# A change to a kernel

A Trainium2 kernel in Tile. Each change is traced through the code before it is run; then its result is given, and at the end why.

## The inputs

From the reference program:

~~~python
D_MODEL = 1024
BATCH = 1
SEQ = 1024
DEPTH = 2
MEM_LEN = 256
N_MIXERS = 4
GROUP_WIDTH = D_MODEL // N_MIXERS
HEAD_DIM = 64
GROUP_HEADS = GROUP_WIDTH // HEAD_DIM
Q_BLOCK = 128
RET_CHUNK = 128
RET_THETA = 10000.0
CONV_WIDTH = 4
LRU_C = 8.0
RWKV_W_RANK = 64
RWKV_A_RANK = 64
RWKV_V_RANK = 32
RWKV_G_RANK = 128
RWKV_GN_EPS = 64e-5
XATTN_HEADS = 4
XATTN_HEAD_DIM = D_MODEL // XATTN_HEADS
D_FF = 4 * D_MODEL
NORM_EPS = 1e-6
FOX_WIDTH = 3 * GROUP_WIDTH + GROUP_HEADS
LRU_WIDTH = 2 * GROUP_WIDTH
RWKV_WIDTH = 3 * GROUP_WIDTH + RWKV_W_RANK + RWKV_A_RANK + RWKV_G_RANK
RET_WIDTH = 4 * GROUP_WIDTH
FOX_OFF = 0
LRU_OFF = FOX_OFF + FOX_WIDTH
RWKV_OFF = LRU_OFF + LRU_WIDTH
RET_OFF = RWKV_OFF + RWKV_WIDTH
IN_WIDTH = RET_OFF + RET_WIDTH
kernel_name = 'hybrid_parallel_heads_decoder'
F32 = jnp.float32
~~~

The reference program's inputs, by name, type and shape:

~~~text
x: float32 [1, 1024, 1024]
mem: float32 [1, 256, 1024]
norm_mix_pre: float32 [2, 1024]
norm_mix_post: float32 [2, 1024]
norm_xa_pre: float32 [2, 1024]
norm_xa_post: float32 [2, 1024]
norm_mem: float32 [2, 1024]
norm_mlp_pre: float32 [2, 1024]
norm_mlp_post: float32 [2, 1024]
w_in: float32 [2, 1024, 3332]
w_out: float32 [2, 1024, 1024]
fox_f_bias: float32 [2, 4]
lru_conv_w: float32 [2, 4, 256]
lru_conv_b: float32 [2, 256]
lru_ra_w: float32 [2, 4, 64, 64]
lru_ra_b: float32 [2, 256]
lru_ri_w: float32 [2, 4, 64, 64]
lru_ri_b: float32 [2, 256]
lru_lambda: float32 [2, 256]
rwkv_mu: float32 [2, 1024]
rwkv_w0: float32 [2, 256]
rwkv_w2: float32 [2, 64, 256]
rwkv_a0: float32 [2, 256]
rwkv_a2: float32 [2, 64, 256]
rwkv_g2: float32 [2, 128, 256]
rwkv_k_k: float32 [2, 256]
rwkv_k_a: float32 [2, 256]
rwkv_r_k: float32 [2, 4, 64]
rwkv_gn_w: float32 [2, 256]
rwkv_gn_b: float32 [2, 256]
rwkv_v0: float32 [1, 256]
rwkv_v1: float32 [1, 256, 32]
rwkv_v2: float32 [1, 32, 256]
ret_gn_w: float32 [2, 256]
xa_wq: float32 [2, 1024, 1024]
xa_wk: float32 [2, 1024, 1024]
xa_wv: float32 [2, 1024, 1024]
xa_wo: float32 [2, 1024, 1024]
mlp_w1: float32 [2, 1024, 4096]
mlp_w2: float32 [2, 4096, 1024]
~~~

## The kernel

This version passes the check below. Parts that the changes do not touch are left out, as marked.

~~~python
from contextlib import ExitStack
import concourse.bass as bass
import concourse.tile as tile
from concourse import mybir
F32 = mybir.dt.float32
F32R = mybir.dt.float32r
BF16 = mybir.dt.bfloat16
AF = mybir.ActivationFunctionType
ALU = mybir.AluOpType
AX = mybir.AxisListType
PSUM = bass.MemoryType.PSUM
DRAM = bass.MemoryType.DRAM
D = 1024
S = 1024
MEM = 256
L = 2
G = 256
FF = 4096
EPS = 1e-6
GN_EPS = 64e-5
NT = S // 128
PP = {}
LAG = 2
N0, N1, LRU_N, RET0 = 3, 3, 3, 20
def _pp_layout():
    off = 0
    for name, n in (
        ("mu", 8), ("w0", 2), ("a0", 2), ("k_k", 2), ("k_a", 2), ("r_k", 2), ("v0", 2),
        ("conv_w", 8), ("conv_b", 2), ("ra_b", 2), ("ri_b", 2), ("lam", 2), ("ret_w", 2),
        ("gn_w", 4), ("gn_b", 4), ("f_b", 4),
    ):
        PP[name] = (off, n)
        off += n
    return off
NPP = _pp_layout()
def seq(*gens):
    for g in gens:
        yield from g
def alternate(*gens):
    gens = list(gens)
    while gens:
        gens = [g for g in gens if next(g, gens) is not gens]
        yield
class Kern:
    def __init__(self, ctx, tc, I, out):
        self.tc = tc
        self.nc = tc.nc
        self.I = I
        self.out = out
        pool = lambda name, **kw: ctx.enter_context(tc.tile_pool(name=name, **kw))
        self.cst = pool("cst", bufs=1)
        self.sm = pool("sm", bufs=2)
        self.big = pool("big", bufs=1)
        self.ps = pool("ps", bufs=1, space=PSUM)
        self.dr = pool("dr", bufs=1, space=DRAM)
        self.n = 0
        self.regctx = None
        self.nb = {"h": 16, "r": 16, "wr": 2, "wh": 5, "wl": 5, "x": 2, "xs": 2, "g": 2}
        self.npb = {"d": 2, "u": 4, "r": 2}
    def nm(self, s):
        self.n += 1
        return f"{s}_{self.n}"
    def open_region(self, name):
        if self.regctx is not None:
            self.regctx.close()
        self.regctx = ExitStack()
        self.reg = self.regctx.enter_context(self.tc.tile_pool(name=self.nm("reg" + name), bufs=1, reuse_waits="tile"))
    def slot(self, tag, shape=(128, 1024), dtype=F32, name="t"):
        return (self.reg if tag == "r" else self.big).tile(list(shape), dtype, name=self.nm(name), tag=tag, bufs=self.nb[tag])
    def psum(self, tag, shape=(128, 512), name="p"):
        full = self.ps.tile([128, 512], F32, name=self.nm(name), tag="ps_" + tag, bufs=self.npb[tag])
        n = 1
        for s in shape[1:]:
            n *= s
        ap = full[0:shape[0], 0:n]
        if len(shape) == 3:
            ap = ap.rearrange("p (a b) -> p a b", a=shape[1])
        elif len(shape) == 4:
            ap = ap.rearrange("p (a b c) -> p a b c", a=shape[1], b=shape[2])
        return ap
    def small(self, shape, tag, bufs=2):
        return self.sm.tile(list(shape), F32, name=self.nm(tag), tag=tag, bufs=bufs)
    def dram(self, shape, name):
        return self.dr.tile(list(shape), F32, name=self.nm(name), tag=self.nm("d" + name))
    def dma(self, out, in_):
        return self.nc.sync.dma_start(out, in_)
    def consts(self):
        nc = self.nc
        self.ident = self.cst.tile([128, 128], F32, name="ident")
        self.dma(self.ident, self.I["ident"])
        self.identb = self.cst.tile([128, 128], BF16, name="identb")
# ... lines 92 to 94 left out
        self.cmaskb = self.cst.tile([128, 128], BF16, name="cmaskb")
        nc.vector.tensor_copy(self.cmaskb, cm)
        self.neghalf = self.cst.tile([128, 16], F32, name="neghalf")
        nc.vector.memset(self.neghalf, -0.5)
        self.pp = self.cst.tile([128, L, NPP], F32, name="pp")
        self.dma(self.pp, self.I["pp"].rearrange("l p n -> p l n"))
        self.pd = self.cst.tile([128, L, 24], F32, name="pd")
        pp, pd = self.pp, self.pd
        def col(name):
            o, n = PP[name]
            return pp[:, :, o:o + n]
        for i, name in enumerate(("w0", "a0", "v0", "ra_b", "ri_b", "ret_w")):
            nc.vector.tensor_scalar(pd[:, :, 2 * i:2 * i + 2], col(name), 0.5, None, ALU.mult)
        nc.vector.tensor_scalar(pd[:, :, 12:14], col("k_a"), -1.0, 1.0, ALU.mult, ALU.add)
# ... lines 109 to 111 left out
        nc.scalar.activation(t, lam, AF.Abs)
        nc.scalar.activation(t, t, AF.Exp, scale=-1.0)
        nc.scalar.activation(t, t, AF.Ln, bias=1.0)
        m = self.small([128, L, 2], "lam1", 1)
# ... lines 116 to 118 left out
    def par(self, l, name, i, rows=slice(0, 128)):
        o, n = PP[name]
        return self.pp[rows, l, o + i:o + i + 1]
    def half(self, l, name, i):
        o = 2 * ("w0", "a0", "v0", "ra_b", "ri_b", "ret_w").index(name)
        return self.pd[:, l, o + i:o + i + 1]
    def split(self, h, lo, src):
        self.nc.scalar.copy(h, src)
        self.nc.vector.tensor_tensor(lo, src, h, ALU.subtract)
    def wunit(self, src, n=1024, tags=("wh", "wl")):
        raw = self.slot("wr", name="wraw")
        self.dma(raw[:, 0:n], src)
        h = self.slot(tags[0], dtype=F32R, name="wh")
        lo = self.slot(tags[1], dtype=F32R, name="wl")
        self.split(h[:, 0:n], lo[:, 0:n], raw[:, 0:n])
        return h, lo
    def mm3(self, ps, wh, wl, xh, xl, first, last):
        mm = self.nc.tensor.matmul
        mm(ps, wh, xl, start=first, stop=False)
        mm(ps, wh, xh, start=False, stop=False)
        mm(ps, wl, xh, start=False, stop=last)
    def dense_fm_y(self, units, hT, evac, ahead=3, paired=0):
        units = list(units)
        n = len(units) - paired
        ws = [self.wunit(u) for _, u in units[0:ahead]]
        for i, half in [(i, h) for i in range(n) for h in (0, 1)] + [(i, h) for h in (0, 1) for i in range(n, n + paired)]:
            if half == 0 and i + ahead < len(units):
                ws.append(self.wunit(units[i + ahead][1]))
            wh, wl = (w.rearrange("p (k c) -> p k c", k=8) for w in ws[i])
            ps = self.psum("d")
            for k in range(8):
                xh, xl = hT[half][k // 2]
                self.mm3(ps, wh[:, k], wl[:, k], xh[:, k % 2], xl[:, k % 2], k == 0, k == 7)
                if k < 7:
                    yield
            evac(units[i][0], half, ps)
            yield
    def mm3m(self, ps, xh, xl, wh, wl, first, last):
        mm = self.nc.tensor.matmul
        mm(ps, xl, wh, start=first, stop=False)
        mm(ps, xh, wh, start=False, stop=False)
        mm(ps, xh, wl, start=False, stop=last)
    def dense_fm(self, units, hT, evac, group=4, halves=(0, 1), ws=None):
        units = list(units)
        for g0 in range(0, len(units), group):
            if ws is None or g0:
                ws = [self.wunit(u) for _, u in units[g0:g0 + group]]
            for half in halves:
                for j, (m, _) in enumerate(units[g0:g0 + group]):
                    wh, wl = (w.rearrange("p (k c) -> p k c", k=8) for w in ws[j])
                    ps = self.psum("d")
                    for k in range(8):
                        xh, xl = hT[half][k // 2]
                        self.mm3(ps, wh[:, k], wl[:, k], xh[:, k % 2], xl[:, k % 2], k == 0, k == 7)
                    evac(m, half, ps)
        return ws
    def rstd(self, ss, n, eps, k=1, ph=""):
        nc = self.nc
        t = self.small([128, max(k, 1)], "rs0" + ph, 3)
        nc.gpsimd.tensor_scalar(t[:, 0:k], ss, 1.0 / n, eps, ALU.mult, ALU.add)
        r = self.small([128, max(k, 1)], "rs1" + ph, 3)
        nc.gpsimd.tensor_tensor(r[:, 0:k], t[:, 0:k], self.neghalf[:, 0:k], ALU.pow)
        return r[:, 0:k]
    def gain(self, l, i):
        g = self.slot("g", name="gain")
        self.dma(g, self.I["gains"][l, i:i + 1, :].partition_broadcast(128))
        return g
    def new_hT(self, tag):
        r = []
        for half in range(2):
            r.append([
                tuple(self.slot(tag, (128, 2, 512), F32R, name="hT") for _ in range(2))
                for _ in range(4)
            ])
        return r
    def hT_half(self, tag):
        return [
            tuple(self.slot(tag, (128, 2, 512), F32R, name="hT") for _ in range(2))
            for _ in range(4)
        ]
    def scaled(self, x, g):
        nc = self.nc
        xs = self.slot("xs", name="xsn")
        ss = self.small([128, 1], "ssn", 3)
        nc.scalar.activation(xs, x, AF.Square, accum_out=ss)
        r = self.rstd(ss, D, EPS)
        nc.vector.scalar_tensor_tensor(xs, x, r, g, ALU.mult, ALU.mult)
        return xs
    def turn(self, xs, dst, c0, pst="u"):
        nc = self.nc
        for b in range(2):
            pt = self.psum(pst, (128, 4, 128), "pt")
            for j in range(4):
                k = 4 * b + j
                nc.tensor.transpose(pt[:, j, :], xs[:, k * 128:(k + 1) * 128], self.ident)
            for j in range(2):
                h, lo = dst(2 * b + j)
                self.split(h[:, :, c0:c0 + 128], lo[:, :, c0:c0 + 128], pt[:, 2 * j:2 * j + 2, :])
    def pre_norm(self, x, g, dst, c0):
        self.turn(self.scaled(x, g), dst, c0)
    def post_norm(self, ya, yb, x, g, pst="u"):
        nc = self.nc
        V = nc.vector
# ... lines 222 to 228 left out
        for y, sl in ((ya, slice(0, 512)), (yb, slice(512, 1024))):
            V.tensor_tensor(y, y, g[:, sl], ALU.mult)
            V.scalar_tensor_tensor(x[:, sl], y, r, x[:, sl], ALU.mult, ALU.add)
    def turn_late(self, late, dst, tag, pst="u"):
        xs, tt = late.pop(0)
        half, c0 = tt // 4, (tt % 4) * 128
        if tt % 4 == 0:
            dst[half] = self.hT_half(tag)
        self.turn(xs, lambda kp: dst[half][kp], c0, pst)
    def load_x(self, xd, tt):
        x = self.slot("x", name="x")
        self.dma(x, xd[tt])
        return x
    def out_proj(self, w, src, gpost, gpre, xin, xout, tw, tag, dst):
        ws = [[], []]
        def weights(n):
            for kp in range(4):
                u = self.wunit(w[n, kp], tags=("wh", "wl") if n == 0 else (tw, tw))
                ws[n].append(tuple(t.rearrange("p (k c) -> p k c", k=2) for t in u))
        weights(0)
        gp = gn = None
        late = []
        for half in range(2):
            ops, y0 = [], []
            for n in range(2):
                for j in range(4):
                    tt = 4 * half + j
                    if n == 0:
# ... lines 257 to 261 left out
                        self.split(mh, ml, raw)
                        ops.append((mh, ml))
                    elif ws[1] == []:
                        weights(1)
                        gp = self.gain(*gpost)
                        gn = self.gain(*gpre)
                    mh, ml = ops[j]
                    ps = self.psum("d" if n else "u")
                    for k in range(8):
                        wh, wl = ws[n][k // 2]
                        self.mm3m(ps, mh[:, k], ml[:, k], wh[:, k % 2], wl[:, k % 2], k == 0, k == 7)
                        if k < 7:
                            yield
                    if n == 0:
                        y0.append(ps)
                    else:
                        x = self.load_x(xin, tt)
                        self.post_norm(y0[j], ps, x, gp, "r")
                        self.dma(xout[tt], x)
                        late.append((self.scaled(x, gn), tt))
                    if len(late) > 2 or late and n == 0:
                        self.turn_late(late, dst, tag, "r")
                    yield
        while late:
            self.turn_late(late, dst, tag, "r")
    def first_norm(self):
        gn = self.gain(0, 0)
        xin = self.xd[0]
        dst = [None, None]
        for tt in range(NT):
            half, c0 = tt // 4, (tt % 4) * 128
            if tt % 4 == 0:
                dst[half] = self.hT_half("h")
            x = self.load_x(xin, tt)
            self.pre_norm(x, gn, lambda kp: dst[half][kp], c0)
        return dst
    def spill(self, dst, half, ps, st, scale=1.0):
        nc = self.nc
        if half == 0:
            st[0] = self.slot("xs", name="spl")
        nc.scalar.activation(st[0][:, 512 * half:512 * half + 512], ps, AF.Copy, scale=scale)
        if half == 1:
            self.dma(dst, st[0])
    def w_in_fm(self, l, units, hT, dsts, scale=1.0):
        nc = self.nc
        W = self.I["w_fm"]
        def evac(m, half, ps):
            st = self.slot("xs", (128, 512), name="spl")
            nc.scalar.activation(st, ps, AF.Copy, scale=scale)
            self.dma(dsts[m][:, 512 * half:512 * half + 512], st)
        yield from self.dense_fm_y([(i, W[l, m]) for i, m in enumerate(units)], hT, evac)
    def w_in_tm(self, hT, w, dst):
        nc = self.nc
        ws = [self.wunit(w[kp]) for kp in range(4)]
        ws = [tuple(t.rearrange("p (k c) -> p k c", k=2) for t in u) for u in ws]
        for tt in range(NT):
            half, c0 = tt // 4, (tt % 4) * 128
            ps = self.psum("d")
            for k in range(8):
                xh, xl = hT[half][k // 2]
                wh, wl = ws[k // 2]
                self.mm3m(ps, xh[:, k % 2, c0:c0 + 128], xl[:, k % 2, c0:c0 + 128], wh[:, k % 2], wl[:, k % 2],
                          k == 0, k == 7)
                if k < 7:
                    yield
            st = self.slot("xs", (128, 512), name="spt")
            nc.scalar.copy(st, ps)
            self.dma(dst[tt], st)
            yield
    def w_in_vf(self, l, hT, dst):
        nc = self.nc
        W = self.I["w_vf"]
        ws = []
        for k0, n in ((0, 3), (3, 3), (6, 2)):
            h, lo = self.wunit(W[l, :, k0 * 260:(k0 + n) * 260], n * 260)
            for j in range(n):
                ws.append((h[:, j * 260:(j + 1) * 260], lo[:, j * 260:(j + 1) * 260]))
        for tt in range(NT):
            half, c0 = tt // 4, (tt % 4) * 128
            ps = self.psum("d", (128, 260))
            for k in range(8):
                xh, xl = hT[half][k // 2]
                wh, wl = ws[k]
                self.mm3m(ps, xh[:, k % 2, c0:c0 + 128], xl[:, k % 2, c0:c0 + 128], wh, wl, k == 0, k == 7)
                if k % 2:
                    yield
            st = self.slot("xs", (128, 260), name="spt")
            nc.scalar.copy(st, ps)
            self.dma(dst[tt], st)
            yield
    def q(self, shape=(128, 2, 256), name="rq", dtype=F32):
        return self.reg.tile(list(shape), dtype, name=self.nm(name), tag="q", bufs=32)
    def rwkv_setup(self, l, proj, vout, vfirst, mixd):
        st = dict(l=l, proj=proj, vout=vout, vfirst=vfirst, mixd=mixd)
        halo = self.small([128, 8, 1], f"halo{l}", 1)
        self.nc.vector.memset(halo, 0.0)
        M = self.small([128, 2, 64], "M", 2)
        self.nc.vector.memset(M, 0.0)
        c = self.q((128, 512), "rwc")
        self.dma(c, self.I["rwkc"][:, 0:512])
        sc = self.q((128, 288), "rws")
        self.dma(sc, self.I["rwkc"][:, 512:800])
        w = self.q((128, 512), "rww")
        self.dma(w, self.I["rw_w"][l, :, 0:512])
        st.update(halo=halo, M=M, msk=c[:, 0:128], bon=c[:, 128:256],
                  sel=c[0:4, 256:512].rearrange("p (a b) -> p a b", a=2), scm=sc[:, 0:256], m16=sc[:, 256:288],
                  w2a2=w[:, 0:256], g2=w[:, 256:512])
        if l > 0:
            v = self.q((128, 320), "rwv")
            self.dma(v, self.I["rw_w"][l, :, 512:832])
            st.update(v1=v[:, 0:64].rearrange("p (a b) -> p a b", a=2), v2=v[0:32, 64:320])
        return st
    def rwkv_prep(self, st, qr, o):
        nc = self.nc
        V, A, P, T = nc.vector, nc.scalar, nc.gpsimd, nc.tensor
# ... lines 377 to 381 left out
        R = self.q
        BON = st["bon"]
        o["qr"] = qr
        def shifted(i, E):
# ... lines 386 to 389 left out
            for ct in range(2):
                A.activation(d[:, ct], raw[:, ct], AF.Copy, scale=self.pd[:, l, 16 + 2 * i + ct:17 + 2 * i + ct])
                A.activation(raw[:, ct], raw[:, ct], AF.Copy, scale=self.par(l, "mu", 2 * i + ct))
            E.tensor_tensor(d[:, :, 1:256], d[:, :, 1:256], raw[:, :, 0:255], ALU.add)
            hl = halo[:, 2 * i:2 * i + 2, :]
# ... lines 395 to 399 left out
        A.activation(wg[0:64, 0], wg[0:64, 0], AF.Tanh)
        A.activation(wg[:, 1], wg[:, 1], AF.Tanh, scale=0.5)
        V.tensor_scalar(wg[:, 1], wg[:, 1], 0.5, 0.5, ALU.mult, ALU.add)
        k = shifted(1, V)
# ... lines 404 to 407 left out
        for ct in range(2):
            T.matmul(pu[:, ct], st["w2a2"][0:64, ct * 128:ct * 128 + 128], wg[0:64, 0], start=True, stop=True)
            A.activation(ld[:, ct], pu[:, ct], AF.Tanh, bias=self.half(l, "w0", ct), scale=0.5)
        c1 = -0.5 * float(2.718281828459045 ** -0.5)
        V.tensor_scalar(c2(ld), c2(ld), c1, c1, ALU.mult, ALU.add)
# ... lines 413 to 415 left out
        A.activation(c2(Pt), c2(cum), AF.Exp)
        A.activation(c2(cum), c2(cum), AF.Exp, scale=-1.0)
        Pinv = cum
        pend = self.small([128, 2, 4], "pend", 3)
# ... lines 420 to 424 left out
        for ct in range(2):
            T.matmul(pu[:, ct], st["w2a2"][64:128, ct * 128:ct * 128 + 128], wg[64:128, 0], start=True, stop=True)
            A.activation(a[:, ct], pu[:, ct], AF.Tanh, bias=self.half(l, "a0", ct), scale=0.5)
        V.tensor_scalar(c2(a), c2(a), 0.5, 0.5, ALU.mult, ALU.add)
        yield
# ... lines 430 to 436 left out
        for ct in range(2):
            A.activation(kk2[:, ct], k[:, ct], AF.Square, scale=self.par(l, "k_k", ct))
        yield
        pss = self.psum("u", (128, 2, 4))
# ... lines 441 to 466 left out
        AR = [R((128, 4, 2, 64), name="AR") for _ in range(2)]
        BK = [R((128, 4, 2, 64), name="BK") for _ in range(2)]
        V.tensor_tensor(c2(a), c2(kn), c2(a), ALU.mult)
        for ct in range(2):
            V.scalar_tensor_tensor(AR[ct][:, :, 0, 1:64], ch(Pt[:, ct])[:, :, 0:63], -1.0, ch(kn[:, ct])[:, :, 1:64],
                                   ALU.mult, ALU.mult)
            A.activation(AR[ct][:, :, 0, 0:1], ch(kn[:, ct])[:, :, 0:1], AF.Copy, scale=-1.0)
            for h in range(2):
                rs = slice(64 * h, 64 * h + 64)
# ... lines 476 to 501 left out
        X = [R((128, 4, 128), name="X") for _ in range(2)]
# ... lines 503 to 541 left out
    def rwkv_solve(self, st, o):
        nc = self.nc
        V, A, P, T = nc.vector, nc.scalar, nc.gpsimd, nc.tensor
        R = self.q
        Aa, td, qr = o["Aa"], o["td"], o["qr"]
        B = R((32, 2, 16, 16), name="Tb")
# ... lines 548 to 550 left out
        W = [R((128, 2, 2, 2, 64), name="W") for _ in range(2)]
# ... lines 552 to 650 left out
    def rwkv_chain(self, st, o):
        nc = self.nc
        V, A, P, T = nc.vector, nc.scalar, nc.gpsimd, nc.tensor
        AR, Ar, X, Rs, W, AkV, pend = (o[n] for n in ("AR", "Ar", "X", "Rs", "W", "AkV", "pend"))
        M = st["M"]
        heads = [(ct, h, slice(64 * h, 64 * h + 64)) for ct in range(2) for h in range(2)]
        for c in range(4):
# ... lines 658 to 661 left out
            MP = self.small([128, 2, 64], "MP", 1)
            P.tensor_tensor(MP, M, pend[:, :, c:c + 1].to_broadcast([128, 2, 64]), ALU.mult)
            Z = self.small([128, 2, 64], "Z", 2)
# ... lines 665 to 683 left out
            M = st["M"] = Mn
            yield
    def rwkv_out(self, st, o):
        nc = self.nc
        V, A, P, T = nc.vector, nc.scalar, nc.gpsimd, nc.tensor
        l, qr = st["l"], o["qr"]
        c2 = lambda ap: ap.rearrange("p a b -> p (a b)")
        Y = o["AkV"]
# ... lines 692 to 717 left out
    def lru(self, l, proj, mixd):
        nc = self.nc
        V, A, P, T = nc.vector, nc.scalar, nc.gpsimd, nc.tensor
        wt = self.small([128, 2, 2, 64], "lrw", 1)
        self.dma(wt.rearrange("p a b c -> p (a b c)"), self.I["lru_w"][l])
        for ct in range(2):
            xb = self.slot("x", name="lxb")
            self.dma(xb, proj[ct])
            xc = self.slot("x", name="lxc")
            th = self.slot("g", name="lth")
            ti = self.slot("g", name="lti")
            cw = lambda j: self.par(l, "conv_w", 2 * j + ct)
            V.tensor_scalar(xc, xb, cw(3), self.par(l, "conv_b", ct), ALU.mult, ALU.add)
            for j in range(3):
                s = 3 - j
                V.scalar_tensor_tensor(xc[:, s:S], xb[:, 0:S - s], cw(j), xc[:, s:S], ALU.mult, ALU.add)
                yield
            yb = xb
            self.dma(yb, proj[2 + ct])
            for half in range(2):
                sl = slice(512 * half, 512 * half + 512)
                for gate, dst, b in ((0, th, "ra_b"), (1, ti, "ri_b")):
                    pg = self.psum("u")
                    for h in range(2):
                        rs = slice(64 * h, 64 * h + 64)
                        T.matmul(pg[rs], wt[rs, gate, ct], xc[rs, sl], start=True, stop=True)
                    A.activation(dst[:, sl], pg, AF.Tanh, bias=self.half(l, b, ct), scale=0.5)
                    yield
            m2 = self.pd[:, l, 14 + ct:15 + ct]
            A.activation(th, th, AF.Tanh, bias=m2, scale=m2)
            V.scalar_tensor_tensor(ti, ti, 1.0, xc, ALU.add, ALU.mult)
            yield
            rc = xc
            yield
            V.tensor_scalar(rc, th, 1.0, None, ALU.add)
            for qd in range(4):
                V.reciprocal(rc[:, 256 * qd:256 * qd + 256], rc[:, 256 * qd:256 * qd + 256])
            A.activation(th, th, AF.Sqrt)
            yield
            P.tensor_tensor(th, th, rc, ALU.mult)
            P.tensor_tensor(ti, ti, th, ALU.mult)
            yield
            V.tensor_scalar(rc, rc, 2.0, -1.0, ALU.mult, ALU.add)
            hs = th
            yield
            V.tensor_tensor_scan(hs, rc, ti, 0.0, ALU.mult, ALU.add)
            gq = ti
            yield
            A.activation(gq, yb, AF.Square)
            V.tensor_scalar(gq, gq, 0.044715, 1.0, ALU.mult, ALU.add)
            P.tensor_tensor(gq, gq, yb, ALU.mult)
            yield
            A.activation(gq, gq, AF.Tanh, scale=0.7978845608028654)
            yield
            V.scalar_tensor_tensor(gq, gq, 1.0, yb, ALU.add, ALU.mult)
            V.scalar_tensor_tensor(hs, hs, 0.5, gq, ALU.mult, ALU.mult)
            self.dma(mixd[1][ct], hs)
            yield
    def ret(self, l, tmq, tmv, mixd):
        nc = self.nc
        V, A, P, T = nc.vector, nc.scalar, nc.gpsimd, nc.tensor
        H = lambda shape=(128, 512), name="re": self.q(shape, name)
# ... lines 780 to 793 left out
        def rotate(tt):
# ... lines 795 to 807 left out
            P.tensor_tensor(hd(kz), hd(x[:, 256:512]), zeta.unsqueeze(2).to_broadcast([128, 4, 64]), ALU.mult)
            A.activation(sg, g, AF.Tanh, scale=0.5)
            V.scalar_tensor_tensor(sg, sg, 1.0, g, ALU.add, ALU.mult)
            pt = self.psum("r", (128, 4, 128))
# ... lines 812 to 845 left out
                                               ALU.mult, ALU.add)
            A.copy(xs[:, 256:512], po)
            A.activation(xs[:, 0:256], po, AF.Square)
            yield
        def finish(tt, x, vg, xc, xs, qk):
            if tt % 4 == 0:
                out[0] = [H((128, 512), name="ost") for _ in range(2)]
            ost = out[0]
            y, sg = xs[:, 256:512], xc[:, 256:512]
            ss = self.small([128, 4], "ress", 2)
            V.tensor_reduce(ss, hd(xs[:, 0:256]), AX.X, ALU.add)
            r = self.rstd(ss, 64, EPS, 4, "t")
            V.tensor_tensor(hd(y), hd(y), r.unsqueeze(2).to_broadcast([128, 4, 64]), ALU.mult)
            P.tensor_tensor(y, y, sg, ALU.mult)
            py = self.psum("r", (128, 2, 128))
            for ct in range(2):
                T.transpose(py[:, ct], y[:, 128 * ct:128 * ct + 128], self.ident)
                A.activation(ost[ct][:, (tt % 4) * 128:(tt % 4) * 128 + 128], py[:, ct], AF.Copy,
                             scale=self.half(l, "ret_w", ct))
            if tt % 4 == 3:
                t0 = 512 * (tt // 4)
                for ct in range(2):
                    self.dma(mixd[3][ct][:, t0:t0 + 512], ost[ct])
        st = {}
        for tt in range(NT + 2):
            if tt < NT:
                st[tt] = rotate(tt)
                yield
            if 0 <= tt - 1 < NT:
                yield from retain(tt - 1, *st[tt - 1])
            if tt >= 2:
                finish(tt - 2, *st.pop(tt - 2))
                yield
    def fox_gates(self, l, vfd):
        nc = self.nc
        V, A, P, T = nc.vector, nc.scalar, nc.gpsimd, nc.tensor
        f = self.small([128, 8, 4], "fz", 1)
        for tt in range(NT):
            self.dma(f[:, tt], vfd[tt][:, 256:260])
        o, _ = PP["f_b"]
        V.tensor_tensor(f, f, self.pp[:, l, o:o + 4].unsqueeze(1).to_broadcast([128, 8, 4]), ALU.add)
        e = self.small([128, 8, 4], "fe", 1)
        A.activation(e, f, AF.Abs)
        A.activation(e, e, AF.Exp, scale=-1.0)
        A.activation(e, e, AF.Ln, bias=1.0)
        V.tensor_scalar(f, f, 0.0, None, ALU.min)
        V.tensor_tensor(f, f, e, ALU.subtract)
        lf = self.slot("x", (4, 1024), name="lf")
        for b in range(2):
            pf = self.psum("u", (4, 512))
            for j in range(4):
                T.transpose(pf[:, 128 * j:128 * j + 128], f[:, 4 * b + j], self.ident)
            A.copy(lf[:, 512 * b:512 * b + 512], pf)
        one = self.small([4, 1], "fone", 1)
        P.memset(one, 1.0)
        cum = self.slot("x", (4, 1024), name="cum")
        V.tensor_tensor_scan(cum, one.to_broadcast([4, 1024]), lf, 0.0, ALU.mult, ALU.add)
        c2 = [self.slot("g", (4, 1024), F32R, name="cs") for _ in range(2)]
        self.split(c2[0], c2[1], cum)
        cd = [self.dram([4, 1024], "cd") for _ in range(2)]
        for i in range(2):
            self.dma(cd[i], c2[i].bitcast(F32))
        return cd
    def fox(self, l, qkd, vfd, cd, mixd):
        nc = self.nc
        V, A, P, T = nc.vector, nc.scalar, nc.gpsimd, nc.tensor
        n = [0]
        def H(shape=(128, 1024), dtype=F32, name="fo"):
            n[0] += 1
            return self.slot("xgxg"[n[0] - 16] if 16 <= n[0] < 20 else "h", shape, dtype, name=name)
        f32 = lambda ap: ap.bitcast(F32)
        vt = []
        for k0 in (0, 3, 6):
            v = H((128, 3, 4, 65))
            P.memset(v, 1.0)
            for j in range(min(3, NT - k0)):
                self.dma(v[:, j, :, 0:64], vfd[k0 + j][:, 0:256].rearrange("p (h d) -> p h d", h=4))
            vt.append(v)
        def load(h):
            ct, rows = h // 2, slice(64 * (h % 2), 64 * (h % 2) + 64)
            lo, hi = slice(0, 64), slice(64, 128)
            q1, q2, k1, k2 = (H(dtype=F32R) for _ in range(4))
            for r in (lo, hi):
                self.dma(f32(q1[r]), qkd[ct][rows])
            A.copy(q2, f32(q1))
            V.tensor_tensor(q1[hi], f32(q1[hi]), q2[hi], ALU.subtract)
            A.copy(q1[lo], f32(q1[lo]))
            P.memset(f32(q2[64:97]), -1.0)
            P.memset(f32(q2[64:65]), 0.0)
            for r in (lo, hi):
                self.dma(f32(k1[r]), qkd[2 + ct][rows])
            self.dma(f32(k2[lo]), qkd[2 + ct][rows])
            A.copy(k1, f32(k1))
            V.tensor_tensor(k2[lo], f32(k2[lo]), k1[lo], ALU.subtract)
            P.memset(f32(k2[64:97]), 0.0)
            P.memset(f32(k2[64:67]), 1.0)
            P.memset(f32(k2[96:97]), 1.0)
            for i in range(2):
                self.dma(f32(q2[65 + i:66 + i]), cd[i][h:h + 1])
                self.dma(f32(k2[67 + i:68 + i]), cd[i][h:h + 1])
            qk[h] = q1, q2, k1, k2
            yield
        def row_max(h, b):
            q1, q2, k1, k2 = qk[h]
            mc = self.small([128, 4], "fmc", 3)
            for j in range(4):
# ... lines 952 to 954 left out
                for bb in range(b + 1):
# ... lines 956 to 961 left out
                    if last:
                        T.matmul(ps[:, n - 128:n], self.identb, self.cmaskb, start=False, stop=True)
                    V.tensor_reduce(mc[:, j:j + 1] if b == 0 else mx[:, bb:bb + 1], ps, AX.X, ALU.max, negate=True)
                if b == 1:
                    V.tensor_tensor(mc[:, j:j + 1], mx[:, 0:1], mx[:, 1:2], ALU.min)
# ... lines 967 to 974 left out
        def values(ct, b):
            ot = self.q((128, 4, 2, 64), name="fot")
            for hh in range(2):
# ... lines 978 to 980 left out
                for kt in range(4 * b + 4):
                    pT.append(self.q((128, 512), name="fpt"))
                    q0 = max(0, 128 * kt - 512 * b)
                    ps = self.psum("u", (128, 512))
# ... lines 985 to 1010 left out
        for h in (0, 1):
            yield from load(h)
        yield "kv"
        for h in (2, 3):
            yield from load(h)
        rm = [[row_max(h, b) for b in range(2)] for h in range(4)]
        yield from seq(*rm[0], *rm[1])
        yield from alternate(seq(values(0, 0), values(0, 1)), seq(*rm[2], *rm[3]))
        yield from seq(values(1, 0), values(1, 1))
    def mem_kv(self, l, kd, vd):
        nc = self.nc
        V, A, P, T = nc.vector, nc.scalar, nc.gpsimd, nc.tensor
        gm = self.slot("xs", name="gain")
        self.dma(gm, self.I["gains"][l, 6:7, :].partition_broadcast(128))
        mT = [tuple(self.slot(tag, (128, 4, 256), F32R, name="mT") for tag in "xg") for _ in range(2)]
        for mt in range(2):
            x = self.slot("wr", name="mem")
            self.dma(x, self.I["mem"][128 * mt:128 * mt + 128])
            self.pre_norm(x, gm, lambda kp: tuple(t[:, 2 * (kp % 2):2 * (kp % 2) + 2, :] for t in mT[kp // 2]),
                          128 * mt)
        yield
        ws = [self.wunit(self.I["xa_wk"][l, m]) for m in range(3)]
        for m in range(8):
            if m + 3 < 8:
                ws.append(self.wunit(self.I["xa_wk"][l, m + 3]))
            wh, wl = (w.rearrange("p (k c) -> p k c", k=8) for w in ws[m])
            ps = self.psum("d", (128, 256))
            for k in range(8):
                xh, xl = mT[k // 4]
                self.mm3(ps, wh[:, k], wl[:, k], xh[:, k % 4], xl[:, k % 4], k == 0, k == 7)
                if k % 2:
                    yield
            st = self.slot("xs", (128, 256), name="kst")
            A.copy(st, ps)
            self.dma(kd[m // 4][:, m % 4], st)
        for n in range(2):
            ws = [self.wunit(self.I["xa_wv"][l, n, kp]) for kp in range(4)]
            ws = [tuple(t.rearrange("p (k c) -> p k c", k=2) for t in u) for u in ws]
            for mt in range(2):
                ps = self.psum("d")
                for k in range(8):
                    xh, xl = mT[k // 4]
                    wh, wl = ws[k // 2]
                    sl = slice(128 * mt, 128 * mt + 128)
                    self.mm3m(ps, xh[:, k % 4, sl], xl[:, k % 4, sl], wh[:, k % 2], wl[:, k % 2], k == 0, k == 7)
                    yield
                st = self.slot("xs", (128, 512), name="vst")
                A.copy(st, ps)
                self.dma(vd[mt][:, 512 * n:512 * n + 512], st)
    def xattn(self, l, hT, kv, od, after):
        nc = self.nc
        V, A, P, T = nc.vector, nc.scalar, nc.gpsimd, nc.tensor
        q = [None] * 4
        def evac(m, half, ps):
            h = m // 2
            if q[h] is None:
                q[h] = [[self.slot("h", (128, 2, 512), F32R, name="xq") for _ in range(2)] for _ in range(2)]
            qh, ql = (t[:, m % 2] for t in q[h][half])
            A.activation(qh, ps, AF.Copy, scale=1.0 / 16)
            V.scalar_tensor_tensor(ql, ps, 1.0 / 16, qh, ALU.mult, ALU.subtract)
        def memory(h):
            raw = self.slot("wr", (128, 2, 2, 256), name="kvraw")
            self.dma(raw[:, 0], kv[0][h // 2][:, 2 * (h % 2):2 * (h % 2) + 2])
            for mt in range(2):
                self.dma(raw[:, 1, mt], kv[1][mt][:, 256 * h:256 * h + 256])
            m = [self.slot("h", (128, 2, 2, 256), F32R, name="kvm") for _ in range(2)]
            self.split(m[0], m[1], raw)
            return m
# ... lines 1079 to 1096 left out
        def turn(tp, p, ph, pl):
            pt = self.psum("u", (128, 2, 2, 128))
            for j in range(2):
                for mt in range(2):
                    T.transpose(pt[:, mt, j], p[:, j, 128 * mt:128 * mt + 128], self.ident)
            sl = slice(256 * tp, 256 * tp + 256)
            self.split(ph[:, :, sl], pl[:, :, sl], pt.rearrange("p m j t -> p m (j t)"))
        def values(h, half, m, ph, pl):
            for j in range(2):
                ps = self.psum("r")
                c = slice(128 * j, 128 * j + 128)
                for mt in range(2):
                    self.mm3(ps, m[0][:, 1, mt, c], m[1][:, 1, mt, c], ph[:, mt], pl[:, mt], mt == 0, mt == 1)
                st = self.slot("xs", (128, 512), name="xo")
                A.copy(st, ps)
                self.dma(od[h][j][:, 512 * half:512 * half + 512], st)
        units = [(m, self.I["xa_wq"][l, m]) for m in range(8)]
        fill = self.dense_fm_y(units, hT, evac, paired=2)
        for _ in range(32):
            next(fill)
        m = [memory(0)] + [None] * 3
        steps = [(h, half, tp) for h in range(4) for half in range(2) for tp in range(2)]
        p, pT = {}, {}
        for k in range(len(steps) + 2):
            n = 8 if k < 8 or k >= 12 else 4
            if k < len(steps):
                h, half, tp = steps[k]
                p[k] = scores(h, half, tp, m[h])
                if k % 4 == 1 and h < 3:
                    m[h + 1] = memory(h + 1)
            for _ in range(n // 2):
                next(fill, None)
            if 1 <= k <= len(steps):
                h, half, tp = steps[k - 1]
                if tp == 0:
                    pT[h, half] = [self.slot("h", (128, 2, 512), F32R, name="xpT") for _ in range(2)]
                turn(tp, p.pop(k - 1), *pT[h, half])
            if k >= 2 and steps[k - 2][2] == 1:
                h, half, tp = steps[k - 2]
                values(h, half, m[h], *pT.pop((h, half)))
            if k == 15:
                for _ in fill:
                    pass
                fill = after
            for _ in range(n - n // 2):
                next(fill, None)
    def mlp(self, l, hT, gpost, gpre, xin, xout, last):
        nc = self.nc
        V, A, P, T = nc.vector, nc.scalar, nc.gpsimd, nc.tensor
        acc = [self.slot("r", name="acc") for _ in range(NT)]
        nblk = FF // 512
        dst, late = [None, None], []
        for b in range(nblk):
            hid = [None] * 4
            def evac(m, half, ps):
                if half == 0:
                    hid[m] = tuple(self.slot("r", dtype=F32R, name="hid") for _ in range(2))
                hh, ll = hid[m]
                sl = slice(512 * half, 512 * half + 512)
                t = self.slot("xs", (128, 2, 512), name="hr")
                A.activation(t[:, 0], ps, AF.Relu)
                V.scalar_tensor_tensor(t[:, 1], ps, 0.0, t[:, 0], ALU.max, ALU.mult)
                self.split(hh[:, sl], ll[:, sl], t[:, 1])
            self.dense_fm([(m, self.I["mlp_w1"][l, 4 * b + m]) for m in range(4)], hT, evac)
            ws = [self.wunit(self.I["mlp_w2"][l, 4 * b + m]) for m in range(4)]
            if b == nblk - 1:
                gp = self.gain(*gpost)
                gn = None if last else self.gain(*gpre)
            for tt in range(NT):
                half, c0 = tt // 4, (tt % 4) * 128
                for n in range(2):
                    ps = self.psum("d")
                    cs = slice(512 * n, 512 * n + 512)
                    for m in range(4):
                        hh, ll = hid[m]
                        wh, wl = ws[m]
                        sl = slice(128 * tt, 128 * tt + 128)
                        self.mm3m(ps, hh[:, sl], ll[:, sl], wh[:, cs], wl[:, cs], m == 0, m == 3)
                    if b == 0:
                        A.copy(acc[tt][:, cs], ps)
                    else:
                        V.tensor_tensor(acc[tt][:, cs], ps, acc[tt][:, cs], ALU.add)
                if b == nblk - 1:
# ... lines 1180 to 1182 left out
                    if not last:
                        late.append((self.scaled(x, gn), tt))
                        if tt >= LAG:
                            self.turn_late(late, dst, "h")
        while late:
            self.turn_late(late, dst, "h")
        return dst
    def run(self, nl=L, upto=99):
        I = self.I
        tiles = lambda ap: [ap[128 * t:128 * t + 128] for t in range(NT)]
        self.consts()
        self.xd = [tiles(I["x"])] + [[self.dram([128, D], "x") for _ in range(NT)] for _ in range(3 * L - 1)]
        self.xd.append(tiles(self.out))
        self.open_region("k")
        hT = self.first_norm()
        vfirst = None
        for l in range(nl):
            hT = self.layer(l, hT, vfirst)
            vfirst = self.vout
        self.regctx.close()
    def layer(self, l, hT, vfirst):
        I = self.I
        last = l == L - 1
        pj = [self.dram([128, S], "pj") for _ in range(16)]
        mixd = [self.dram([2, 128, S], "mx") for _ in range(4)]
        tq = [self.dram([128, 512], "tq") for _ in range(NT)]
        tv = [self.dram([128, 512], "tv") for _ in range(NT)]
        vf = [self.dram([128, 260], "vf") for _ in range(NT)]
        vout = [self.dram([128, S], "vo") for _ in range(2)]
        self.vout = vout
        self.open_region("m")
        def weave(chains, fill, n):
            chains = [c for c in chains]
            while chains:
                chains = [c for c in chains if next(c, self) is not self]
                for _ in range(n):
                    next(fill, None)
        def dense():
            yield from self.w_in_fm(l, range(12, 16), hT, pj[12:16])
            lru = self.lru(l, pj[12:16], mixd)
            for g in (self.w_in_fm(l, range(8, 10), hT, pj[8:10], 0.125), self.w_in_fm(l, range(10, 12), hT, pj[10:12]),
                      self.w_in_vf(l, hT, vf)):
                for i, _ in enumerate(g):
                    if i % LRU_N == 0:
                        next(lru, None)
                    yield
            for _ in lru:
                yield
            cd = self.fox_gates(l, vf)
            mem = self.mem_kv(l, *kv)
            next(mem)
            yield
            yield from self.w_in_tm(hT, I["w_ret"][l, 1], tv)
            for i, _ in enumerate(self.w_in_tm(hT, I["w_ret"][l, 0], tq)):
                tm[0] = i
                yield
            for x in self.fox(l, pj[8:12], vf, cd, mixd):
                yield
                if x == "kv":
                    yield from mem
        def ret():
            while tm[0] < RET0:
                yield
            yield from self.ret(l, tq, tv, mixd)
        tm = [0]
        kv = [self.dram([128, 4, 256], "kd") for _ in range(2)], [self.dram([128, D], "vd") for _ in range(2)]
        order = (6, 7, 2, 3, 0, 1, 4, 5)
        first = self.w_in_fm(l, order, hT, [pj[m] for m in order])
        for i in range(16 * 5):
            next(first)
        st = self.rwkv_setup(l, pj, vout, vfirst, mixd)
        fill = seq(first, dense())
        oq = [{} for _ in range(4)]
        weave([seq(self.rwkv_prep(st, 0, oq[0]), self.rwkv_solve(st, oq[0]))], fill, N0)
        for i in range(4):
            ch = [seq(self.rwkv_chain(st, oq[i]), self.rwkv_out(st, oq[i]))]
            if i < 3:
                ch.append(seq(self.rwkv_prep(st, i + 1, oq[i + 1]), self.rwkv_solve(st, oq[i + 1])))
            else:
                ch.append(ret())
            weave(ch, fill, N1)
        for _ in fill:
            pass
        self.open_region("a")
        x = self.xd[3 * l:3 * l + 4]
        od = [self.dram([2, 128, S], "xo") for _ in range(4)]
        hT = [None, None]
        for _ in self.out_proj(I["w_out"][l], mixd, (l, 1), (l, 2), x[0], x[1], "h", "r", hT):
            pass
        hO = [None, None]
        after = self.out_proj(I["xa_wo"][l], od, (l, 3), (l, 4), x[1], x[2], "r", "h", hO)
        self.xattn(l, hT, kv, od, after)
        for _ in after:
            pass
        hT = hO
        return self.mlp(l, hT, (l, 5), None if last else (l + 1, 0), x[2], x[3], last)
def _host(inp):
    import numpy as np
    f = np.float32
    g = {k: np.asarray(v) for k, v in inp.items()}
    A = {}
    A["x"] = np.ascontiguousarray(g["x"][0])
    A["mem"] = np.ascontiguousarray(g["mem"][0])
    A["gains"] = np.stack([g["norm_mix_pre"], g["norm_mix_post"], g["norm_xa_pre"], g["norm_xa_post"],
                           g["norm_mlp_pre"], g["norm_mlp_post"], g["norm_mem"]], axis=1)
    def stat(w):
        l, k, n = w.shape
        return np.ascontiguousarray(
            w.reshape(l, k // 128, 128, n // 128, 128).transpose(0, 3, 2, 1, 4)).reshape(l, n // 128, 128, k)
    def mov(w):
        l, k, n = w.shape
        return np.ascontiguousarray(
            w.reshape(l, k // 256, 2, 128, n // 512, 512).transpose(0, 4, 1, 3, 2, 5)
        ).reshape(l, n // 512, k // 256, 128, 1024)
    w = g["w_in"]
    F, LR, RW, RE = 0, 772, 1284, 2308
    A["w_fm"] = stat(np.concatenate([w[:, :, RW:RW + 1024], w[:, :, 0:512], w[:, :, LR:LR + 512]], axis=2))
    vf = w[:, :, 512:772]
    A["w_vf"] = np.ascontiguousarray(vf.reshape(L, 8, 128, 260).transpose(0, 2, 1, 3)).reshape(L, 128, 2080)
    A["w_ret"] = mov(w[:, :, RE:RE + 1024])
    A["w_out"] = mov(g["w_out"])
    A["xa_wo"] = mov(g["xa_wo"])
# ... lines 1305 to 1316 left out
    lw = np.zeros((L, 128, 2, 2, 64), f)
    for i, nme in enumerate(("lru_ra_w", "lru_ri_w")):
        for h in range(4):
            ct, o = h // 2, 64 * (h % 2)
# ... lines 1321 to 1323 left out
    def put(name, v, l0=0):
        o, n = PP[name]
        v = np.asarray(v)
        pp[l0:, :, o:o + n] = v.reshape(v.shape[0], n, 128).transpose(0, 2, 1)
# ... lines 1328 to 1370 left out
        ps = slice(64 * (h % 2), 64 * (h % 2) + 64)
# ... lines 1372 to 1376 left out
def kernel(**inputs):
    import numpy as np
    import concourse.bacc as bacc
    from concourse.bass_utils import run_bass_kernel_spmd
    arrays = _host(inputs)
    nc = bacc.Bacc("TRN2", target_bir_lowering=False, num_devices=1)
    aps = {k: nc.dram_tensor("in_" + k, v.shape, F32, kind="ExternalInput").ap() for k, v in arrays.items()}
    out = nc.dram_tensor("out", (S, D), F32, kind="ExternalOutput").ap()
    with tile.TileContext(nc) as tc, ExitStack() as ctx:
        Kern(ctx, tc, aps, out).run()
    r = run_bass_kernel_spmd(nc, [{"in_" + k: v for k, v in arrays.items()}], core_ids=[0])
    return np.asarray(r.results[0]["out"]).reshape(1, S, D)
~~~

## The check

Each version is built for the chip and then run in the instruction-level simulator with its race detector on. The run must end, and the outputs must be finite and agree with the reference within bounds. A version can fail by a data race, a semaphore race, a deadlock, NaN or inf, wrong values, a read of memory that it has not written, or a refusal by the build. The simulator fills memory that was never written with NaN and refuses most reads of bytes that still belong to an earlier tile. Tile gives a tile its slot at its first write; tiles of one tag take their slots in the order in which the code first writes them, while other ready work may be reordered; a deadlock over slots is found when the kernel is built. The race detector takes semaphore waits and drains, with what follows from them, as order. Queue order serves between TensorE's matmuls and transposes, except in the row-tile case below; on another engine it does not order a compute instruction's write after an earlier compute instruction's read, whatever the distance. It also counts as data races, when nothing orders them, two engines on one PSUM bank and 32-partition quadrant, reads included; two matmuls from different row tiles of one tiling mode into one bank and quadrant; and two Pool instructions in which different Q7 cores both read or both write the same 16 partitions, the cores being counted from each operand's start partition. A wait on an engine's compute instruction covers its earlier compute instructions. Most reads of SBUF or PSUM bytes last written under another tensor's name are refused, padding included.

## Change 1, to the kernel above

~~~diff
--- before.py
+++ after.py
@@ -22,6 +22,7 @@
 PP = {}
 LAG = 2
 N0, N1, LRU_N, RET0 = 3, 3, 3, 20
+SIDE = 6
 def _pp_layout():
     off = 0
     for name, n in (
@@ -302,18 +303,21 @@
         nc.scalar.activation(st[0][:, 512 * half:512 * half + 512], ps, AF.Copy, scale=scale)
         if half == 1:
             self.dma(dst, st[0])
-    def w_in_fm(self, l, units, hT, dsts, scale=1.0):
+    def w_in_fm(self, l, units, hT, dsts):
         nc = self.nc
         W = self.I["w_fm"]
         def evac(m, half, ps):
             st = self.slot("xs", (128, 512), name="spl")
-            nc.scalar.activation(st, ps, AF.Copy, scale=scale)
+            nc.scalar.activation(st, ps, AF.Copy, scale=0.125 if m in (8, 9) else 1.0)
             self.dma(dsts[m][:, 512 * half:512 * half + 512], st)
-        yield from self.dense_fm_y([(i, W[l, m]) for i, m in enumerate(units)], hT, evac)
-    def w_in_tm(self, hT, w, dst):
-        nc = self.nc
-        ws = [self.wunit(w[kp]) for kp in range(4)]
-        ws = [tuple(t.rearrange("p (k c) -> p k c", k=2) for t in u) for u in ws]
+        yield from self.dense_fm_y([(m, W[l, m]) for m in units], hT, evac)
+    def w_in_tm(self, hT, w, dst, ahead):
+        nc = self.nc
+        ws = []
+        for kp in range(4):
+            ws.append(tuple(t.rearrange("p (k c) -> p k c", k=2) for t in self.wunit(w[kp])))
+            if kp < ahead:
+                yield
         for tt in range(NT):
             half, c0 = tt // 4, (tt % 4) * 128
             ps = self.psum("d")
@@ -336,6 +340,7 @@
             h, lo = self.wunit(W[l, :, k0 * 260:(k0 + n) * 260], n * 260)
             for j in range(n):
                 ws.append((h[:, j * 260:(j + 1) * 260], lo[:, j * 260:(j + 1) * 260]))
+        yield
         for tt in range(NT):
             half, c0 = tt // 4, (tt % 4) * 128
             ps = self.psum("d", (128, 260))
@@ -876,7 +881,7 @@
             if tt >= 2:
                 finish(tt - 2, *st.pop(tt - 2))
                 yield
-    def fox_gates(self, l, vfd):
+    def fox_gates(self, l, vfd, cd):
         nc = self.nc
         V, A, P, T = nc.vector, nc.scalar, nc.gpsimd, nc.tensor
         f = self.small([128, 8, 4], "fz", 1)
@@ -890,22 +895,24 @@
         A.activation(e, e, AF.Ln, bias=1.0)
         V.tensor_scalar(f, f, 0.0, None, ALU.min)
         V.tensor_tensor(f, f, e, ALU.subtract)
+        yield
+        yield
         lf = self.slot("x", (4, 1024), name="lf")
         for b in range(2):
             pf = self.psum("u", (4, 512))
             for j in range(4):
                 T.transpose(pf[:, 128 * j:128 * j + 128], f[:, 4 * b + j], self.ident)
             A.copy(lf[:, 512 * b:512 * b + 512], pf)
+        yield
         one = self.small([4, 1], "fone", 1)
         P.memset(one, 1.0)
         cum = self.slot("x", (4, 1024), name="cum")
         V.tensor_tensor_scan(cum, one.to_broadcast([4, 1024]), lf, 0.0, ALU.mult, ALU.add)
         c2 = [self.slot("g", (4, 1024), F32R, name="cs") for _ in range(2)]
         self.split(c2[0], c2[1], cum)
-        cd = [self.dram([4, 1024], "cd") for _ in range(2)]
         for i in range(2):
             self.dma(cd[i], c2[i].bitcast(F32))
-        return cd
+        yield
     def fox(self, l, qkd, vfd, cd, mixd):
         nc = self.nc
         V, A, P, T = nc.vector, nc.scalar, nc.gpsimd, nc.tensor
@@ -1217,41 +1224,49 @@
                 chains = [c for c in chains if next(c, self) is not self]
                 for _ in range(n):
                     next(fill, None)
-        def dense():
-            yield from self.w_in_fm(l, range(12, 16), hT, pj[12:16])
+        def dense(done):
             lru = self.lru(l, pj[12:16], mixd)
-            for g in (self.w_in_fm(l, range(8, 10), hT, pj[8:10], 0.125), self.w_in_fm(l, range(10, 12), hT, pj[10:12]),
-                      self.w_in_vf(l, hT, vf)):
-                for i, _ in enumerate(g):
-                    if i % LRU_N == 0:
-                        next(lru, None)
-                    yield
-            for _ in lru:
+            vfg = self.w_in_vf(l, hT, vf)
+            for i, _ in enumerate(first, done + 1):
+                if i > 16 * 12 and i % LRU_N == 0:
+                    next(lru, None)
+                if i == 16 * 16 - 8:
+                    next(vfg)
                 yield
-            cd = self.fox_gates(l, vf)
+            tvg, tqg = (self.w_in_tm(hT, I["w_ret"][l, i], t, n) for i, t, n in ((1, tv, 2), (0, tq, 1)))
+            for i, _ in enumerate(vfg):
+                if i % LRU_N == 0:
+                    next(lru, None)
+                if i in (26, 32):
+                    next(tvg)
+                yield
+            cd = [self.dram([4, 1024], "cd") for _ in range(2)]
             mem = self.mem_kv(l, *kv)
-            next(mem)
-            yield
-            yield from self.w_in_tm(hT, I["w_ret"][l, 1], tv)
-            for i, _ in enumerate(self.w_in_tm(hT, I["w_ret"][l, 0], tq)):
+            side = seq(lru, self.fox_gates(l, vf, cd), mem)
+            for i, _ in enumerate(tvg):
+                if i % SIDE == 0 and i < 50:
+                    next(side)
+                if i == 56:
+                    next(tqg)
+                yield
+            for i, _ in enumerate(tqg):
                 tm[0] = i
                 yield
             for x in self.fox(l, pj[8:12], vf, cd, mixd):
                 yield
                 if x == "kv":
-                    yield from mem
+                    yield from side
         def ret():
             while tm[0] < RET0:
                 yield
             yield from self.ret(l, tq, tv, mixd)
         tm = [0]
         kv = [self.dram([128, 4, 256], "kd") for _ in range(2)], [self.dram([128, D], "vd") for _ in range(2)]
-        order = (6, 7, 2, 3, 0, 1, 4, 5)
-        first = self.w_in_fm(l, order, hT, [pj[m] for m in order])
+        first = self.w_in_fm(l, (6, 7, 2, 3, 0, 1, 4, 5, 12, 13, 14, 15, 8, 9, 10, 11), hT, pj)
         for i in range(16 * 5):
             next(first)
         st = self.rwkv_setup(l, pj, vout, vfirst, mixd)
-        fill = seq(first, dense())
+        fill = dense(16 * 5)
         oq = [{} for _ in range(4)]
         weave([seq(self.rwkv_prep(st, 0, oq[0]), self.rwkv_solve(st, oq[0]))], fill, N0)
         for i in range(4):
~~~

### Trace

1. The diff, hunk by hunk.
 - `SIDE = 6` is new, a stride.
 - `w_in_fm`: scale now by unit number, and `dsts[m]` indexes all of `pj`.
 - `w_in_tm`: weights are loaded one by one, with a yield after the first `ahead` (tags wr, wh, wl).
 - `w_in_vf`: a yield after its weights.
 - `fox_gates`: becomes a generator with four yields, `cd` passed in.
 - `dense`: reordered, with `vfg`, `tvg`, `tqg` started early and `side = seq(lru, fox_gates, mem)` stepped inside the `tvg` loop.
 - `first` now holds 16 units; `fill = dense(16 * 5)`.

2. Unit numbers. The list `(6, 7, 2, 3, 0, 1, 4, 5, 12, 13, 14, 15, 8, 9, 10, 11)` passes `(m, W[l, m])`, so `evac` gets m itself and writes `pj[m]`. Units 8 and 9 keep 0.125, and the rest take 1.0. Every `pj` entry is written once by both halves, so this alteration is sound.

3. Is `lru` stepped before its inputs exist? Each unit gives 16 yields. Units 12 to 15 sit at positions 8 to 11 and finish at yield 192. The enumeration starts at 81 and steps `lru` for `i > 192`, first at 195. `pj[12]` to `pj[15]` are written in code before that, so the DRAM reads follow their writers.

4. How far does `lru` get? In `first` it is stepped at 195, 198, ..., 255, which is 21 times. `vfg` has 8 tiles of 5 yields, 40 items after its leading yield. Multiples of 3 from 0 to 39 give 14 steps, 35 in all. One ct of `lru` yields 3 (conv) + 4 (gates) + 9 = 16, so 32 for both. The 33rd call ends it, and the default `None` absorbs the rest. `lru` is therefore exhausted before `side` is first stepped.

5. Weight slots up to `tvg`. Tags wh and wl hold 5 each. Number the wh tiles: `first` takes 0 to 15. At i = 248 (unit 11, at position 15, half done) `next(vfg)` takes 16, 17, 18. They take over from 11, 12 and 13, whose matmuls are all earlier in code. At i = 26 and i = 32 of `vfg`, `tvg` takes 19 and 20, in place of 14 and 15, both finished. Live then: 3 vf + 2 tv = 5. When the `tvg` loop starts, tiles 21 and 22 replace vf tiles 16 and 17, finished. So far no tile waits on later work.

6. What does `side` do inside the `tvg` loop? That loop has 8 tiles of 8 yields, i = 0 to 63. `if i % SIDE == 0 and i < 50` fires at 0, 6, 12, 18, 24, 30, 36, 42, 48: nine steps.
 - Steps 1 to 4 (i = 0, 6, 12, 18) consume the four yields of `fox_gates`: gates, empty, `lf`, `cum` and `cd`.
 - Step 5 (i = 24) enters `mem_kv` and runs gain, `mT` and both `pre_norm` calls up to its bare `yield`.
 - Step 6 (i = 30) continues past that yield.
 The old code took only `next(mem)` before `tv`, and drained mem in fox at `"kv"`.

7. Step 6 runs `ws = [self.wunit(self.I["xa_wk"][l, m]) for m in range(3)]`, then at m = 0 appends a fourth. So wh tiles 23, 24, 25, 26 (wk0 to wk3) are requested while tv tiles 19 to 22 are live until tt = 7. Tile 23 gets the slot of vf tile 18. Tile 24 must wait for a release. Is that already a cycle? The tv matmuls at tt 4 to 7 read only tv weights, `hT` and a "d" bank, none of which come from wk1 to wk3. `tvg` can thus finish, and these tiles only wait. It closes here, with a stall.

8. mem's first bank. Steps 6 to 9 issue k = 0..1, 2..3, 4..5, 6..7 of m = 0 into one "d" tile and stop at the yield after k = 7. Its evacuation is in code after that yield, reached only by `yield from side` at `"kv"`. Its `st` is an "xs" tile, which in tag order follows all `spt` tiles of tv and tq. One of the two "d" slots is therefore held until tq has written its last `spt`. tv and tq can still pass through the other slot, one tile at a time, so this alone does not lock.

9. Now `tqg`. At i = 56 `next(tqg)` requests wh tile 27 (tq0). Its next resumption, in the `tqg` loop, requests 28, 29, 30 (tq1 to tq3) before any tq matmul. First writes of a tag go in code order: wk1, wk2, wk3, tq0, tq1, tq2, tq3. Slots: after tv ends and the m = 0 matmuls release wk0, five are free. They go to wk1, wk2, wk3, tq0, tq1. tq2 finds none.

10. Who can free one?
 - wk1, wk2 and wk3 are read only by mem's m = 1, 2, 3 matmuls, which come after the tq loop in code. m = 1 writes a new "d" tile, and that tag's first writes also go in code order: all eight tq "d" tiles come first.
 - tq0 and tq1 are released only after tt = 7 of tq.
 - tq's tt = 0 tile needs k = 0 to 7, and k = 4 reads `ws[2]`, which is tq2. Without it the first tq "d" tile is never evacuated. The other "d" slot is mem's m = 0 tile, whose `st` waits behind tq's `spt` tiles.
 So tq2 waits on wk1's release, that waits on m = 1's bank, that waits on tq's banks, and they wait on tq2. Reordering of ready work does not help, since nothing in the ring is ready. The wl tag has the same count.

11. Remaining places. `fox_gates` reads `vf` after all of `vfg`, and `cd` is written at step 4, ahead of `load`. `lf` and `cum` (x) and `c2` (g) follow lru's tiles and precede `mT`, two slots each, all released by the end of step 4's work. `tm[0]` is still set by the tq loop, so `ret` opens at 20. The omitted lines of fox, ret and the rwkv routines do not touch wh or wl in what is printed around them, and the cycle does not need them.

12. Weighing: no misdirected data or unordered access turned up in the hunks above. The nine `side` steps carry `mem_kv` beyond its first yield and place four wh/wl tiles ahead of tq's four in a ring of five, with their consumers behind tq. This is met on every schedule and when the slots are assigned at build. The forecast is a deadlock over slots.

Verdict before the run: it deadlocks (chance of passing: 4 in 100).

### Result

The version deadlocked.

~~~text
DeadlockException: Deadlock detected!
Tile rtz_3332_18519 (needed by I-18520, InstDMACopy from kernel.py::87) is waiting for a slot of tag 'rtz' of pool 'sm' (bufs=1); all of that tag's slots are held by rtz_917_4787.
Tile fo_864_4345 (needed by I-4346, InstMemset from kernel.py::927) is waiting for a slot of tag 'h' of pool 'big' (bufs=16); all of that tag's slots are held by hT_122_263, hT_123_264, hT_124_265, hT_125_266, hT_126_267, hT_127_268, hT_128_269, hT_129_270, hT_86_143, hT_87_144, hT_88_145, hT_89_146, hT_90_147, hT_91_148, hT_92_149, hT_93_150.
Tile fo_1036_5344 (needed by I-5348, InstDMACopy from kernel.py::87) is waiting for a slot of tag 'x' of pool 'big' (bufs=2); all of that tag's slots are held by mT_693_3248, mT_695_3250.
Tile wraw_876_4418 (needed by I-4419, InstDMACopy from kernel.py::87) is waiting for a slot of tag 'wr' of pool 'big' (bufs=2); all of that tag's slots are held by wraw_761_3744, wraw_764_3750.
Tile wh_762_3746 (needed by I-3748, InstTensorCopy from kernel.py::127) is waiting for a slot of tag 'wh' of pool 'big' (bufs=5); all of that tag's slots are held by wh_719_3371, wh_722_3377, wh_725_3383, wh_747_3659, wh_759_3740.
Tile p_785_3847 (needed by I-3848, InstMatmult from kernel.py::159) is waiting for a slot of tag 'ps_d' of pool 'ps' (bufs=2); all of that tag's slots are held by p_727_3387, p_767_3756.
If the tiles on a line above must be live at the same time, raise bufs= for their tag or give some of them another tag.
  line 1400, in kernel: with tile.TileContext(nc) as tc, ExitStack() as ctx:
~~~

## Trying a fix

Steps 9 and 10 found this. `wh_762` is tq2; its five slots hold wk1 to wk3 (`wh_719`, `wh_722`, `wh_725`), tq0 (`wh_747`) and tq1 (`wh_759`). `p_727` is mem's unevacuated bank; `p_767` is tq's first. `side` must stop at mem's bare yield.

~~~diff
--- before.py
+++ after.py
@@ -1245,5 +1245,5 @@
             side = seq(lru, self.fox_gates(l, vf, cd), mem)
             for i, _ in enumerate(tvg):
-                if i % SIDE == 0 and i < 50:
+                if i % SIDE == 0 and i < 30:
                     next(side)
                 if i == 56:
~~~

Steps at 0, 6, 12, 18 and 24 finish the gates and leave `mem_kv` at its bare yield. Its weights and first bank then follow tq in code, so tq0 to tq3 fit in five slots once tv ends. `mT` still holds both x and g slots until mem drains before fox's sixteenth tile, as in the passing kernel. Left-out users of shared tags remain the main risk, a small one. Chance of passing: 91 in 100.

The patched version passed the check.

The pass bears out the cause: with five steps at `SIDE = 6`, the build ends and all checks hold, in the simulator only, with nothing run on a chip. The patch cures the fault for the check. It gives up the four later `side` steps, so the first `xa_wk` weights and matmuls no longer sit inside the tv loop.

## Why change 1 failed

Deciding rule: by the check, a tag's first writes go in code order, and a slot is freed only after its tile's last access. In a ring of five, tq's four leave room for only one weight that is requested ahead of them and whose last reader lies behind tq; here there were three, wk1 to wk3. The earlier kernel was protected by a single `next(mem)`, which stopped at the bare `yield` until `"kv"`.

On a chip. The build stops while the instructions are being ordered, so no program exists and nothing reaches a chip.

The trace in hindsight. Steps 9 and 10 decided it and hold, with step 8 for the bank that stays open. Step 12 is wrong in one detail: it puts the consumers of all four early weights behind tq, but wk0 is read by the m = 0 matmuls inside the tv loop, so only wk1 to wk3 stay held, as step 10 has it.

The recounts hold: 21 + 14 = 35 `lru` steps against 32 yields, nine `side` steps at i = 0 to 48, wk0 to wk3 requested at i = 30, tq0 at i = 56. The patched version keeps the first five steps, and its pass agrees with step 6's count.

Step 7 is borne out as it was left: tv finished, since no holder on the `wh` line is a tv weight. The message has no separate line for the `wl` count in step 10. No deciding step rested on left-out lines.

To carry over. When a generator is stepped early inside another loop, count its yields to find which tiles it requests there. Where those tiles' last readers come behind later tiles of the same tag, check that the early tiles and all the later ones needed at once fit together in the tag's `bufs`.
